# Loading and splitting the first expert's weights during routing, with the weight buffers shared between the route and experts phases

A Trainium2 kernel in raw Bass, reviewed for correctness before it was run.

## The reference

~~~python
import jax, jax.numpy as jnp
from jax import lax
import numpy as np
D_MODEL = 1024
BATCH = 1
SEQ = 4096
DEPTH = 2
N_A_LAYERS = DEPTH // 2
N_B_LAYERS = DEPTH - N_A_LAYERS
POOL_WINDOWS = (2, 4, 8, 16)
N_POOL_GROUPS = len(POOL_WINDOWS)
POOL_GROUP = D_MODEL // N_POOL_GROUPS
MAX_POOL = max(POOL_WINDOWS)
HEAD_DIM = 64
N_Q_HEADS = D_MODEL // HEAD_DIM
N_KV_HEADS = 4
Q_PER_KV = N_Q_HEADS // N_KV_HEADS
WINDOW = 128
BLOCK = 128
ROPE_THETA = 10000.0
N_GROUPS = 4
EXPERTS_PER_GROUP = 8
N_EXPERTS = N_GROUPS * EXPERTS_PER_GROUP
TOP_K_IN_GROUP = 2
D_EXPERT = 512
PLE_DIM = 256
EPS = 1e-6
kernel_name = 'yoco_pool_swa_sink_hier_moe_ple'
def rmsnorm(x, g):
    xf = x.astype(jnp.float32)
    y = xf * lax.rsqrt(jnp.mean(xf * xf, axis=-1, keepdims=True) + EPS)
    return (y * g.astype(jnp.float32)).astype(x.dtype)
def rope_tables(positions):
    inv = ROPE_THETA ** (-jnp.arange(0, HEAD_DIM, 2, dtype=jnp.float32) / HEAD_DIM)
    ang = positions.astype(jnp.float32)[..., None] * inv
    return jnp.cos(ang)[:, :, None, :], jnp.sin(ang)[:, :, None, :]
def apply_rope(x, cos, sin):
    xf = x.astype(jnp.float32)
    x1, x2 = jnp.split(xf, 2, axis=-1)
    out = jnp.concatenate([x1 * cos - x2 * sin, x2 * cos + x1 * sin], axis=-1)
    return out.astype(x.dtype)
def pool_mixer(hn, w_pool, scale):
    B, S, D = hn.shape
    xg = hn.reshape(B, S, N_POOL_GROUPS, POOL_GROUP).astype(jnp.float32)
    c = jnp.cumsum(xg, axis=1)
    c = jnp.pad(c, ((0, 0), (MAX_POOL, 0), (0, 0), (0, 0)))
    t = jnp.arange(S)
    means = []
    for gi, w in enumerate(POOL_WINDOWS):
        win_sum = c[:, MAX_POOL:, gi] - c[:, MAX_POOL - w:MAX_POOL - w + S, gi]
        cnt = jnp.minimum(t + 1, w).astype(jnp.float32)
        means.append(win_sum / cnt[None, :, None])
    d = (jnp.stack(means, axis=2) - xg).astype(hn.dtype)
    y = jnp.einsum('bsgc,gce->bsge', d, w_pool).reshape(B, S, D)
    return y * scale
def shared_kv(h, g_kv, w_k, w_v, cos, sin):
    B, S, _ = h.shape
    hn = rmsnorm(h, g_kv)
    k = apply_rope((hn @ w_k).reshape(B, S, N_KV_HEADS, HEAD_DIM), cos, sin)
    v = (hn @ w_v).reshape(B, S, N_KV_HEADS, HEAD_DIM)
    return k, v
def banded_blocks(t, nb):
    B = t.shape[0]
    tp = jnp.pad(t, ((0, 0), (BLOCK, 0), (0, 0), (0, 0)))
    tb = tp.reshape(B, nb + 1, BLOCK, N_KV_HEADS, HEAD_DIM)
    return jnp.concatenate([tb[:, :-1], tb[:, 1:]], axis=2)
def swa_sink_attention(hn, w_q, w_o, sinks, k, v, cos, sin):
    B, S, D = hn.shape
    nb = S // BLOCK
    q = apply_rope((hn @ w_q).reshape(B, S, N_Q_HEADS, HEAD_DIM), cos, sin)
    q = (q * (HEAD_DIM ** -0.5)).reshape(B, nb, BLOCK, N_KV_HEADS, Q_PER_KV, HEAD_DIM)
    kb = banded_blocks(k, nb)
    vb = banded_blocks(v, nb)
    s = jnp.einsum('bnqkgd,bnjkd->bnkgqj', q, kb).astype(jnp.float32)
    i = jnp.arange(BLOCK)[:, None]
    j = jnp.arange(2 * BLOCK)[None, :]
    rel = i + BLOCK - j
    band = (rel >= 0) & (rel < WINDOW)
    valid = (jnp.arange(nb)[:, None, None] > 0) | (j >= BLOCK)[None]
    mask = (band[None] & valid)[None, :, None, None]
    s = jnp.where(mask, s, -jnp.inf)
    sink = sinks.astype(jnp.float32).reshape(1, 1, N_KV_HEADS, Q_PER_KV, 1, 1)
    m = jnp.maximum(jnp.max(s, axis=-1, keepdims=True), sink)
    e = jnp.exp(s - m)
    pr = (e / (jnp.sum(e, axis=-1, keepdims=True) + jnp.exp(sink - m))).astype(vb.dtype)
    o = jnp.einsum('bnkgqj,bnjkd->bnqkgd', pr, vb).reshape(B, S, N_Q_HEADS * HEAD_DIM)
    return o @ w_o
def hierarchical_moe(hn, w_grp, b_grp, w_exp_r, b_exp_r, w_gate, w_up, w_down):
    B, S, D = hn.shape
    T = B * S
    xt = hn.reshape(T, D)
    gl = (xt @ w_grp).astype(jnp.float32) + b_grp.astype(jnp.float32)
    gp = jax.nn.softmax(gl, axis=-1)
    pg, gsel = lax.top_k(gp, 1)
    el = ((xt @ w_exp_r).astype(jnp.float32) + b_exp_r.astype(jnp.float32))
    el = el.reshape(T, N_GROUPS, EXPERTS_PER_GROUP)
    el_sel = jnp.take_along_axis(el, gsel[:, :, None], axis=1)[:, 0]
    top_logit, eidx = lax.top_k(el_sel, TOP_K_IN_GROUP)
    gates = pg * jax.nn.softmax(top_logit, axis=-1)
    expert_id = gsel * EXPERTS_PER_GROUP + eidx
    flat_e = expert_id.reshape(-1)
    flat_tok = jnp.repeat(jnp.arange(T, dtype=jnp.int32), TOP_K_IN_GROUP)
    flat_g = gates.reshape(-1)
    order = jnp.argsort(flat_e)
    stok = flat_tok[order]
    sg = flat_g[order]
    group_sizes = jnp.bincount(flat_e, length=N_EXPERTS).astype(jnp.int32)
    xs = xt[stok]
    a = jax.nn.silu(lax.ragged_dot(xs, w_gate, group_sizes)) * lax.ragged_dot(xs, w_up, group_sizes)
    y = lax.ragged_dot(a, w_down, group_sizes) * sg[:, None].astype(xs.dtype)
    out = jnp.zeros((T, D), y.dtype).at[stok].add(y)
    return out.reshape(B, S, D).astype(hn.dtype)
def per_layer_embedding(h, p_i, g_ple, w_ple_gate, w_ple_up):
    gate = jax.nn.sigmoid(rmsnorm(h, g_ple) @ w_ple_gate)
    return h + gate * (p_i @ w_ple_up)
def setup_inputs(seed: int = 0) -> dict:
    key = jax.random.key(seed)
    ks = jax.random.split(key, 32)
    f32 = jnp.float32
    def nrm(k, shape, scale):
        return jax.random.normal(k, shape, f32) * scale
    D = D_MODEL
    QD = N_Q_HEADS * HEAD_DIM
    KD = N_KV_HEADS * HEAD_DIM
    positions = (jnp.arange(SEQ, dtype=jnp.int32)[None, :]
                 + jax.random.randint(ks[2], (BATCH, 1), 0, 1024, dtype=jnp.int32))
    return {
        'x': nrm(ks[0], (BATCH, SEQ, D), 1.0),
        'p': nrm(ks[1], (DEPTH, BATCH, SEQ, PLE_DIM), 1.0),
        'positions': positions,
        'g_mix': 1.0 + nrm(ks[3], (DEPTH, D), 0.05),
        'g_ffn': 1.0 + nrm(ks[4], (DEPTH, D), 0.05),
        'pool_w': nrm(ks[5], (N_A_LAYERS, N_POOL_GROUPS, POOL_GROUP, POOL_GROUP), POOL_GROUP ** -0.5),
        'pool_scale': 1.0 + nrm(ks[6], (N_A_LAYERS, D), 0.1),
        'g_kv': 1.0 + nrm(ks[7], (D,), 0.05),
        'w_k': nrm(ks[8], (D, KD), D ** -0.5),
        'w_v': nrm(ks[9], (D, KD), D ** -0.5),
        'w_q': nrm(ks[10], (N_B_LAYERS, D, QD), D ** -0.5),
        'w_o': nrm(ks[11], (N_B_LAYERS, QD, D), QD ** -0.5),
        'sinks': nrm(ks[12], (N_B_LAYERS, N_Q_HEADS), 0.5),
        'w_group_router': nrm(ks[13], (DEPTH, D, N_GROUPS), D ** -0.5),
        'b_group_router': nrm(ks[14], (DEPTH, N_GROUPS), 0.01),
        'w_expert_router': nrm(ks[15], (DEPTH, D, N_EXPERTS), D ** -0.5),
        'b_expert_router': nrm(ks[16], (DEPTH, N_EXPERTS), 0.01),
        'w_exp_gate': nrm(ks[17], (DEPTH, N_EXPERTS, D, D_EXPERT), D ** -0.5),
        'w_exp_up': nrm(ks[18], (DEPTH, N_EXPERTS, D, D_EXPERT), D ** -0.5),
        'w_exp_down': nrm(ks[19], (DEPTH, N_EXPERTS, D_EXPERT, D), D_EXPERT ** -0.5),
        'g_ple': 1.0 + nrm(ks[20], (DEPTH, D), 0.05),
        'w_ple_gate': nrm(ks[21], (DEPTH, D, D), D ** -0.5),
        'w_ple_up': nrm(ks[22], (DEPTH, PLE_DIM, D), 0.5 * PLE_DIM ** -0.5),
        'g_final': 1.0 + nrm(ks[23], (D,), 0.05),
    }
def reference(x, p, positions, g_mix, g_ffn, pool_w, pool_scale, g_kv, w_k, w_v, w_q, w_o, sinks,
              w_group_router, b_group_router, w_expert_router, b_expert_router,
              w_exp_gate, w_exp_up, w_exp_down, g_ple, w_ple_gate, w_ple_up, g_final):
    cos, sin = rope_tables(positions)
    h = x
    k_sh = None
    v_sh = None
    for i in range(DEPTH):
        hn = rmsnorm(h, g_mix[i])
        if i < N_A_LAYERS:
            h = h + pool_mixer(hn, pool_w[i], pool_scale[i])
        else:
            jb = i - N_A_LAYERS
            h = h + swa_sink_attention(hn, w_q[jb], w_o[jb], sinks[jb], k_sh, v_sh, cos, sin)
        h = h + hierarchical_moe(rmsnorm(h, g_ffn[i]), w_group_router[i], b_group_router[i],
                                 w_expert_router[i], b_expert_router[i],
                                 w_exp_gate[i], w_exp_up[i], w_exp_down[i])
        h = per_layer_embedding(h, p[i], g_ple[i], w_ple_gate[i], w_ple_up[i])
        if i == N_A_LAYERS - 1:
            k_sh, v_sh = shared_kv(h, g_kv, w_k, w_v, cos, sin)
    return rmsnorm(h, g_final)
_drawn_inputs = setup_inputs
def setup_inputs(seed=0):
    import zlib
    import numpy as np
    out = dict(_drawn_inputs(seed))
    spreads = {}
    factors = {'g_kv': 4.008,
     'sinks': 24.594,
     'b_group_router': 3.15,
     'b_expert_router': 2.951,
     'g_ple': 5.188}
    for name, (base, spread) in spreads.items():
        noise = np.random.default_rng([zlib.crc32(name.encode()), seed]).standard_normal(out[name].shape)
        drawn = base * np.exp(spread * noise) if base else spread * noise
        out[name] = __import__('jax').numpy.asarray(drawn.astype(out[name].dtype))
    for name, factor in factors.items():
        out[name] = (out[name] * factor).astype(out[name].dtype)
    return out
~~~

## The kernel before

This version passed the check below.

Parts that the change does not touch are left out, as marked.

~~~python
from contextlib import ExitStack
import numpy as np
import concourse.bass as bass
from concourse import mybir
F32 = mybir.dt.float32
BF16 = mybir.dt.bfloat16
I32 = mybir.dt.int32
U32 = mybir.dt.uint32
ALU = mybir.AluOpType
ACT = mybir.ActivationFunctionType
AX_X = mybir.AxisListType.X
P = 128
D = 1024
T = 4096
NT = T // P
KD = D // P
WINDOWS = (2, 4, 8, 16)
POOL_GROUP = D // len(WINDOWS)
TAIL = max(WINDOWS)
HEAD = 64
NQ = 16
NKV = 4
KVW = NKV * HEAD
NGRP = 4
EPG = 8
NE = NGRP * EPG
NLOG = NGRP + NE
F = 512
KF = F // P
PLE = 256
KPLE = PLE // P
EPS = 1e-6
NEG = -1.0e30
MAX_TILES = 2 * NT + NE
WCHUNK = 2048
NCHUNK = 3 * D * F // P // WCHUNK
POOL_CHUNKS = 3
CT = 3
CW = CT * P
MIN_WIDTH = 64
Y_TILES = MAX_TILES + CT
MAX_CHUNKS = 2 * ((MAX_TILES + (CT - 1) * NE + 2 * CT - 1) // (2 * CT))
Y_OPEN = 2
DOWN_OPEN = 1
A_OPEN = 1
THIRD = 171.0
FAR = float(2 ** 20)
INV_FREQ = (np.float32(10000.0) ** (-np.arange(0, HEAD, 2, dtype=np.float32) / np.float32(HEAD))).astype(np.float32)
# ... lines 49 to 54 left out
class Mem:
# ... lines 56 to 58 left out
    def sb(self, name, shape, dt=F32):
        return self.stack.enter_context(self.nc.sbuf_tensor(f"{self.tag}_{name}", shape, dt))
    def ps(self, name, shape, dt=F32):
        return self.stack.enter_context(self.nc.psum_tensor(f"{self.tag}_ps_{name}", shape, dt))
    def sem(self, name):
        return self.nc.alloc_semaphore(f"{self.tag}_{name}")
# ... lines 65 to 73 left out
def constants_phase(nc, C):
    with ExitStack() as stack:
# ... lines 76 to 123 left out
        def _(dve):
# ... lines 125 to 133 left out
            for g, w in enumerate(WINDOWS):
                dve.scalar_tensor_tensor(out=C.band[:, g, :], in0=keep[:, g, :], scalar=1.0 / w, in1=C.ident[:],
                                         op0=ALU.mult, op1=ALU.subtract).then_inc(band_ready, 1)
                dve.tensor_tensor(band_first[:, g, :], inv_count[:, g, :], C.ident[:],
                                  ALU.subtract).then_inc(band_ready, 1)
            dve.tensor_copy(C.band_prev[:], band_prev[:])
            dve.wait_ge(band_ready, 15)
            dve.tensor_copy(C.band_first[:, 0], band_first[:]).then_inc(band_ready, 1)
            dve.wait_ge(band_ready, 16)
            dve.tensor_tensor(C.band_first[:, 1], band_first[:], C.band_first[:, 0], ALU.subtract)
def load_router(nc, sp, A, m_wr, m_bias, layer, loaded):
    with nc.allow_non_contiguous_dma(reason="router columns, once"):
        sp.dma_start(m_wr[:, :, 0:NGRP],
                     A["w_group_router"][layer].rearrange("(k p) n -> p k n", p=P)).then_inc(loaded, 16)
        sp.dma_start(m_wr[:, :, NGRP:NLOG],
                     A["w_expert_router"][layer].rearrange("(k p) n -> p k n", p=P)).then_inc(loaded, 16)
        sp.dma_start(m_bias[:, 0:NGRP], row(A["b_group_router"][layer])).then_inc(loaded, 16)
        sp.dma_start(m_bias[:, NGRP:NLOG], row(A["b_expert_router"][layer])).then_inc(loaded, 16)
def pool_phase(nc, A, C):
    RING = 4
    with ExitStack() as stack:
# ... lines 155 to 189 left out
        block = stack.enter_context(nc.Block())
        def steps(eng, step):
            for s in range(-2, RING):
                step(s, s % RING)
# ... lines 194 to 201 left out
        def _(sp):
# ... lines 203 to 212 left out
            def step(s, r):
# ... lines 214 to 216 left out
                if has(s - 1):
# ... lines 218 to 220 left out
                    sp.dma_start(spare_t[s - 1 + (Y_TILES - NT)], zeros[:]).then_inc(spare_filled, 16)
                    sp.wait_ge(lo_done, s)
                    sp.dma_start(row_t[s - 1], hrow[u][:]).then_inc(row_stored[u], 16)
            steps(sp, step)
# ... lines 225 to 243 left out
        def _(act):
            def step(s, r):
                if has(s - 2):
                    act.wait_ge(T_done, s - 1)
                    wait(act, log_done, s - 2)
                    act.activation(hnT[:], ps_T[:], ACT.Copy).then_inc(hnT_done, 1)
                if has(s):
                    act.wait_ge(pool_done, s + 1)
                    wait(act, mix_done, s)
                    act.activation(pooled[:], ps_pool[:], ACT.Copy).then_inc(pooled_done, 1)
                if has(s - 1):
                    act.wait_ge(h1_done, s)
                    wait(act, ssh_done, s - 1)
                    act.activation(junk_h[:], h1[(r - 1) % 2][:], ACT.Square, accum_out=ssh[:]).then_inc(ssh_done, 1)
                if has(s + 1):
                    i = (r + 1) % RING
                    act.wait_ge(rsx_done, s + 2)
                    wait(act, pool_done, s - 1)
                    act.activation(xn[i][:, 0, :], x[i][:], ACT.Copy, scale=rsx[:, i:i + 1]).then_inc(xh_done, 1)
                if has(s - 1):
                    u = (r - 1) % 2
                    act.wait_ge(hn_done, s)
                    wait(act, row_stored[u], done(s - 3, u) if has(s - 3) else 0)
                    act.activation(hrow[u][:, 0:D], hn[:], ACT.Copy).then_inc(hi_done, 1)
                if has(s + 2):
                    i = (r + 2) % RING
# ... lines 270 to 274 left out
        def _(dve):
# ... lines 276 to 282 left out
            def step(s, r):
                if isinstance(s, int) and s == 0:
                    weights()
                if has(s - 1):
                    u = (r - 1) % 2
                    dve.wait_ge(mix_done, s)
                    wait(dve, h1_stored[u], done(s - 3, u) if has(s - 3) else 0)
                    dve.tensor_tensor(h1[u][:], ps_mix[:], x[(r - 1) % RING][:], ALU.add).then_inc(h1_done, 1)
                    dve.wait_ge(ssh_done, s)
# ... lines 292 to 297 left out
                if has(s - 1):
                    dve.wait_ge(rsh_done, s)
                    wait(dve, T_done, s - 1)
                    wait(dve, lo_done, s - 1)
                    dve.scalar_tensor_tensor(out=hn[:], in0=h1[u][:], scalar=rsh[:, 0:1], in1=g_ffn[:],
                                             op0=ALU.mult, op1=ALU.mult).then_inc(hn_done, 1)
                if has(s + 1):
                    i = (r + 1) % RING
                    dve.wait_ge(xh_done, s + 2)
                    dve.scalar_tensor_tensor(out=xn[i][:, 1, :], in0=x[i][:], scalar=rsx[:, i:i + 1], in1=xn[i][:, 0, :],
                                             op0=ALU.mult, op1=ALU.subtract).then_inc(xl_done, 1)
                if has(s - 1):
                    dve.wait_ge(hi_done, s)
                    dve.wait_ge(hn_done, s)
                    dve.tensor_tensor(hrow[u][:, D:2 * D], hn[:], hrow[u][:, 0:D], ALU.subtract).then_inc(lo_done, 1)
                if has(s + 2):
                    i = (r + 2) % RING
# ... lines 315 to 349 left out
                    for k in range(KD):
                        g, kk = divmod(k, POOL_GROUP // P)
                        mm = pe.matmul(ps_mix[:, g * POOL_GROUP:(g + 1) * POOL_GROUP], pooled[:, k, :], wpool[:, k, :],
                                       start=kk == 0, stop=kk == POOL_GROUP // P - 1)
                    mm.then_inc(mix_done, 1)
                if has(s - 1):
                    pe.wait_ge(hn_done, s)
                    wait(pe, hnT_done, s - 1)
                    for k in range(KD):
                        mm = pe.transpose(ps_T[:, k, :], hn[:, k * P:(k + 1) * P], C.ident[:])
                    mm.then_inc(T_done, 1)
            steps(pe, step)
def route_phase(nc, C, layer):
    with ExitStack() as stack:
        m = Mem(nc, f"rt{layer}", stack)
        gl = m.sb("gl", [P, NT, 8])
        gmax = m.sb("gmax", [P, NT, 8])
        gidx = m.sb("gidx", [P, NT, 8], U32)
        gsel = m.sb("gsel", [P, NT])
        pen = m.sb("pen", [P, NT, NGRP])
        ex = m.sb("ex", [P, NT, NGRP])
        esum = m.sb("esum", [P, NT])
        el = m.sb("el", [P, NT, NE])
        emax = m.sb("emax", [P, NT, 8])
        eidx = m.sb("eidx", [P, NT, 8], U32)
# ... lines 375 to 397 left out
        hi_f = m.sb("hi_f", [P, 2 * NT])
        B = 8
        is_lo = [m.sb(f"is_lo{c}", [P, B, P], BF16) for c in (0, 1)]
        is_hi = [m.sb(f"is_hi{c}", [P, B, MAX_TILES], BF16) for c in (0, 1)]
        token = [m.sb(f"token{c}", [P, B, 2, MAX_TILES], BF16) for c in (0, 1)]
        part = m.sb("part", [P, 2, MAX_TILES])
        ps_before = m.ps("before", [P, NT, NE])
        ps_total = m.ps("total", [P, NT, NE])
        ps_token = m.ps("token", [P, 512])
        ps_chunk = m.ps("chunk", [1, 3, P])
        s, e_in, e_out, ranked, summed, hot_done, token_done, listed, chunk_mm = m.sems(
            "dve_step exp_in exp_out ranked summed hot_done token_done listed chunk_mm")
        block = stack.enter_context(nc.Block())
        @block.scalar
        def _(act):
            act.wait_ge(e_in, 1)
            act.activation(ex[:], ex[:], ACT.Exp).then_inc(e_out, 1)
            act.wait_ge(e_in, 2)
            act.activation(ediff[:], ediff[:], ACT.Exp).then_inc(e_out, 1)
        @block.tensor
        def _(pe):
            pe.wait_ge(ranked, 1)
            for h in (0, 1):
                tt = slice(h * NT // 2, (h + 1) * NT // 2)
                pe.matmul(ps_before[:, tt, :], C.before[:], both[:, tt, :], start=True, stop=True)
                mm = pe.matmul(ps_total[:, tt, :], C.ones[:], both[:, tt, :], start=True, stop=True)
            mm.then_inc(summed, 1)
            pe.wait_ge(listed, 1)
            for c in range(3):
                mm = pe.matmul(ps_chunk[0:1, c, :], per_chunk[:, c:c + 1], C.ident[:], start=True, stop=True)
# ... lines 428 to 436 left out
        def _(dve):
# ... lines 438 to 442 left out
            L = C.logits
# ... lines 444 to 451 left out
            dve.tensor_tensor(ex[:], gl[:, :, 0:NGRP], gmax[:, :, 0:1].to_broadcast([P, NT, NGRP]),
                              ALU.subtract).then_inc(e_in, 1)
            link(dve.tensor_copy(gsel[:], gidx[:, :, 0]))
            link(dve.tensor_tensor(pen[:], C.iota[:, 0:NGRP].unsqueeze(1).to_broadcast([P, NT, NGRP]),
# ... lines 456 to 465 left out
            link(dve.memset(C.zero[:], 0.0))
            dve.tensor_tensor(ediff[:], emax[:, :, 1], emax[:, :, 0], ALU.subtract).then_inc(e_in, 1)
            for c in (0, 1):
                link(dve.tensor_copy(esel[:, c, :], eidx[:, :, c]))
# ... lines 470 to 556 left out
                link(dve.tensor_tensor(token[w][:, :, 1, :], is_hi[w][:],
                                       C.iota[:, t0:t0 + B].unsqueeze(2).to_broadcast([P, B, MAX_TILES]), ALU.mult))
                dve.sem_inc(hot_done, 1)
            dve.wait_ge(token_done, 2 * NT // B)
            link(dve.tensor_copy(part[:].rearrange("p a b -> p (a b)"), ps_token[:, 0:2 * MAX_TILES]))
            link(dve.scalar_tensor_tensor(out=part[:, 0, :], in0=part[:, 1, :], scalar=float(P), in1=part[:, 0, :],
                                          op0=ALU.mult, op1=ALU.add))
            dve.memset(C.slot_token[:, MAX_TILES:MAX_TILES + 2 * CT], 0)
            dve.tensor_copy(C.slot_token[:, 0:MAX_TILES], part[:, 0, :])
            dve.wait_ge(chunk_mm, 1)
            link(dve.tensor_copy(C.chunks[:, 0:3, :], ps_chunk[:]))
            link(dve.tensor_tensor(C.chunks[:, 3, 0:P - 1], C.chunks[:, 0, 1:P], C.chunks[:, 0, 0:P - 1], ALU.subtract))
def experts_phase(nc, A, C, layer):
    with ExitStack() as stack:
        m = Mem(nc, f"ex{layer}", stack)
        raw = m.sb("raw", [P, NCHUNK, WCHUNK])
        w_hi = [m.sb(f"w_hi{u}", [P, NCHUNK * WCHUNK], BF16) for u in (0, 1)]
        w_lo = [m.sb(f"w_lo{u}", [P, NCHUNK * WCHUNK], BF16) for u in (0, 1)]
        token = m.sb("token", [P, CT], I32)
        xrow = [m.sb(f"xrow{t}", [P, 2 * D], BF16) for t in range(CT)]
        xT = m.sb("xT", [P, 2, KD, CW], BF16)
        silu = [m.sb(f"silu{i}", [P, CW]) for i in (0, 1)]
        a32 = m.sb("a32", [P, CW])
        aT = m.sb("aT", [P, 2, KF, CW], BF16)
        y = m.sb("y", [P, CT, D])
        ps_gate = [m.ps(f"gate{i}", [P, 512]) for i in (0, 1)]
        ps_up = [m.ps(f"up{i}", [P, 512]) for i in (0, 1)]
        ps_y = [m.ps(f"y{n}", [P, 512]) for n in (0, 1)]
        raw_loaded = [m.sem(f"raw_loaded{c}") for c in range(NCHUNK)]
        hi_done, pool_lo, dve_lo, token_done, token_seen, gathered, gather_seen, xT_turned, all_stored = m.sems(
            "hi_done pool_lo dve_lo token_done token_seen gathered gather_seen xT_turned all_stored")
        gate_mm, up_mm, silu_done, a_mul, a_done, down_mm, y_done, y_stored = m.sems(
            "gate_mm up_mm silu_done a_mul a_done down_mm y_done y_stored")
        halves = "l e (h k p) n -> (l e h) p k n"
        src = [A[n].rearrange(halves, p=P, k=WCHUNK // w) for n, w in (("w_exp_gate", F), ("w_exp_up", F), ("w_exp_down", D))]
        y_t = C.y_rows.rearrange("(t p) d -> t p d", p=P)
        block = stack.enter_context(nc.Block())
        def table(eng, kind, q, low, high):
            at = slice(q, q + 1) if isinstance(q, int) else bass.ds(q, 1)
            return eng.value_load(C.chunks[0:1, kind, at], min_val=low, max_val=high)
        def chunks(eng, chunk):
            full = eng.value_load(C.full_pairs[0:1, 0:1], min_val=NE // 2 - 1, max_val=MAX_CHUNKS // 2 - 1)
            with eng.Fori(0, full) as i:
                for u in (0, 1):
                    chunk(2 * i + u, u, True, True)
            chunk(2 * full, 0, True, False)
            chunk(2 * full + 1, 1, False, False)
            return full
        def wait_split(eng, q, c):
            if c < POOL_CHUNKS:
                eng.wait_ge(pool_lo, POOL_CHUNKS * q + c + 1)
            else:
                eng.wait_ge(dve_lo, (NCHUNK - POOL_CHUNKS) * q + c - POOL_CHUNKS + 1)
        def lo_part(eng, q, u, c, lo_done):
            eng.wait_ge(hi_done, NCHUNK * q + c + 1)
            w = slice(c * WCHUNK, (c + 1) * WCHUNK)
            eng.tensor_tensor(w_lo[u][:, w], raw[:, c, :], w_hi[u][:, w], ALU.subtract).then_inc(lo_done, 1)
        @block.sync
        def _(sp):
            def load(q, c, e):
                part, half = divmod(c, 2)
                ap = src[part][layer * 2 * NE + 2 * e + half]
                sp.dma_start(raw[:, c, :].rearrange("p (k n) -> p k n", k=WCHUNK // (D if part == 2 else F)),
                             ap).then_inc(raw_loaded[c], 16)
            def turn_x():
                for t in range(CT):
                    sp.dma_start(xT[:, :, :, t * P:(t + 1) * P].rearrange("p h k n -> p (h k) n"), xrow[t][:],
                                 transpose=True).then_inc(xT_turned, 16)
            def chunk(q, u, follows, refill):
                if refill:
                    e = table(sp, 2, q + 2, 0, NE - 1)
                    for c in range(NCHUNK):
                        wait_split(sp, q + 1, c)
                        load(q + 2, c, e)
                first = table(sp, 0, q, 0, MAX_TILES)
                tiles = table(sp, 3, q, 1, CT)
                if follows:
                    sp.wait_ge(gathered, 16 * CT * (q + 1) + 16 * CT)
                    sp.sem_inc(gather_seen, 1)
                    sp.wait_ge(up_mm, KF * q + KF)
                    sp.sem_inc(gather_seen, 1)
                    turn_x()
                with sp.Fori(0, tiles) as j:
                    sp.wait_ge(y_done, 2 * (first + j) + 2 + Y_OPEN)
                    sp.dma_start(y_t[first + j], y[:, bass.ds(j, 1), :].rearrange("p o d -> p (o d)")).then_inc(y_stored, 16)
            e = table(sp, 2, 0, 0, NE - 1)
            for c in range(NCHUNK):
                load(0, c, e)
            sp.wait_ge(gathered, 16 * CT)
            turn_x()
            e = table(sp, 2, 1, 0, NE - 1)
            for c in range(NCHUNK):
                wait_split(sp, 0, c)
                load(1, c, e)
            full = chunks(sp, chunk)
            stored = table(sp, 0, 2 * full + 2, 1, MAX_TILES + 1)
            sp.wait_ge(y_stored, stored * 16 + Y_OPEN)
            sp.sem_inc(all_stored, 1)
        @block.scalar
        def _(act):
            act.sem_inc(down_mm, DOWN_OPEN)
            def hi_part(q, u, c):
                act.wait_ge(raw_loaded[c], 16 * q + 16)
                act.activation(w_hi[u][:, c * WCHUNK:(c + 1) * WCHUNK], raw[:, c, :], ACT.Copy).then_inc(hi_done, 1)
            def chunk(q, u, follows, refill):
                if follows:
                    first = table(act, 0, q, 0, MAX_TILES)
                    act.wait_ge(down_mm, first * 2 + DOWN_OPEN)
                    for c in (4, 5):
                        hi_part(q + 1, 1 - u, c)
                for f in range(KF):
                    act.wait_ge(gate_mm, KF * q + f + 1)
                    act.wait_ge(a_mul, KF * q + f + 1)
                    act.activation(silu[f % 2][:], ps_gate[f % 2][:, 0:CW], ACT.Silu).then_inc(silu_done, 1)
                if refill:
                    act.wait_ge(up_mm, KF * q + KF)
                    for c in range(4):
                        hi_part(q + 2, u, c)
            for c in range(NCHUNK):
                hi_part(0, 0, c)
            for c in range(4):
                hi_part(1, 1, c)
            chunks(act, chunk)
        @block.gpsimd
        def _(pool):
            def gather(q):
                first = table(pool, 0, q, 0, MAX_TILES + 1)
                pool.tensor_copy(token[:], C.slot_token[:, bass.ds(first, CT)]).then_inc(token_done, 1)
                pool.wait_ge(token_done, q + 1)
                pool.sem_inc(token_seen, 1)
                for t in range(CT):
                    pool.indirect_dma_start(xrow[t][:], None, C.hn_rows,
                                            bass.IndirectOffsetOnAxis(ap=token[:, t:t + 1], axis=0)).then_inc(gathered, 16)
            def chunk(q, u, follows, refill):
                if refill:
                    for c in range(POOL_CHUNKS):
                        lo_part(pool, q + 2, u, c, pool_lo)
                    pool.wait_ge(xT_turned, 16 * CT * (q + 2))
                    gather(q + 2)
            gather(0)
            for c in range(POOL_CHUNKS):
                lo_part(pool, 0, 0, c, pool_lo)
            pool.wait_ge(xT_turned, 16 * CT)
            gather(1)
            for c in range(POOL_CHUNKS):
                lo_part(pool, 1, 1, c, pool_lo)
            chunks(pool, chunk)
        @block.vector
        def _(dve):
            for i in (0, 1):
                dve.memset(ps_gate[i][:, 0:CW], 0.0).then_inc(silu_done, 1)
                dve.memset(ps_up[i][:, 0:CW], 0.0).then_inc(a_mul, 1)
            dve.sem_inc(y_done, Y_OPEN)
            dve.sem_inc(a_done, A_OPEN)
            dve.sem_inc(y_stored, Y_OPEN)
            def gated(q, f):
# ... lines 713 to 718 left out
                dve.wait_ge(a_mul, n + 3)
                dve.tensor_tensor(aT[:, 1, f, :], a32[:], aT[:, 0, f, :], ALU.subtract).then_inc(a_done, 1)
            def chunk(q, u, follows, refill):
                for f in range(KF):
                    gated(q, f)
                    if follows and f < NCHUNK - POOL_CHUNKS:
                        lo_part(dve, q + 1, 1 - u, POOL_CHUNKS + f, dve_lo)
                first = table(dve, 0, q, 0, MAX_TILES)
                dve.wait_ge(y_stored, first * 16 + Y_OPEN)
                with dve.Fori(0, table(dve, 3, q, 1, CT)) as j:
                    for n in (0, 1):
                        dve.wait_ge(down_mm, 2 * (first + j) + n + 1 + DOWN_OPEN)
                        dve.tensor_copy(y[:, bass.ds(j, 1), 512 * n:512 * n + 512].rearrange("p o d -> p (o d)"),
                                        ps_y[n][:]).then_inc(y_done, 1)
            for c in range(POOL_CHUNKS, NCHUNK):
                lo_part(dve, 0, 0, c, dve_lo)
            chunks(dve, chunk)
        @block.tensor
        def _(pe):
            width = pe.shape_register(0)
            def into_f(ps, u, part, f):
                out = ps[:, 0:CW].shape_from_register(width)
                for j in range(KD):
                    at = (part * KD + j) * F + f * P
                    hi, lo = (w[u][:, at:at + P] for w in (w_hi, w_lo))
                    x_hi, x_lo = (xT[:, h, j, :].shape_from_register(width) for h in (0, 1))
                    pe.matmul(out, hi, x_hi, start=j == 0, stop=False)
                    pe.matmul(out, hi, x_lo, start=False, stop=False)
                    mm = pe.matmul(out, lo, x_hi, start=False, stop=j == KD - 1)
                return mm
            def chunk(q, u, follows, refill):
                first = table(pe, 0, q, 0, MAX_TILES)
                pe.move_shape([width], [[(1, table(pe, 1, q, MIN_WIDTH, CW))]])
                pe.wait_ge(xT_turned, 16 * CT * q + 16 * CT)
                for c in range(2):
                    wait_split(pe, q, c)
                for f in range(KF):
# ... lines 756 to 759 left out
                        for c in (2, 3):
                            wait_split(pe, q, c)
                    pe.wait_ge(a_mul, n + 1)
                    into_f(ps_up[f % 2], u, 1, f).then_inc(up_mm, 1)
                wait_split(pe, q, NCHUNK - 1)
                with pe.Fori(0, table(pe, 3, q, 1, CT)) as j:
                    at = bass.ds(j * P, P)
                    for n in (0, 1):
                        pe.wait_ge(y_done, 2 * (first + j) + n - 1 + Y_OPEN)
                        for f in range(KF):
                            pe.wait_ge(a_done, KF * q + f + 1 + A_OPEN)
                            w = slice(2 * KD * F + f * D + n * 512, 2 * KD * F + f * D + (n + 1) * 512)
                            mm = mm3(pe, ps_y[n][:], aT[:, 0, f, at], aT[:, 1, f, at], w_hi[u][:, w], w_lo[u][:, w],
                                     f == 0, f == KF - 1)
                        mm.then_inc(down_mm, 1)
            chunks(pe, chunk)
def split_weights(nc, C, tag, gains, jobs):
    depth = 4
    with ExitStack() as stack:
        m = Mem(nc, tag, stack)
        width = max(job[2].shape[1] for job in jobs)
        raw = [m.sb(f"raw{i}", [P, width]) for i in range(depth)]
        raw_loaded = [m.sem(f"raw_loaded{i}") for i in range(depth)]
        gain_loaded, gain_done, hi_done, lo_done = m.sems("gain_loaded gain_done hi_done lo_done")
        block = stack.enter_context(nc.Block())
        @block.sync
        def _(sp):
# ... lines 787 to 789 left out
            for n, (sources, _, hi, _) in enumerate(jobs):
                wait(sp, lo_done, n - depth + 1)
                for parts, rows in sources:
                    sp.dma_start(raw[n % depth][parts, 0:hi.shape[1]], rows).then_inc(raw_loaded[n % depth], 16)
        loads = [0] * depth
        landed = []
# ... lines 796 to 799 left out
        def _(act):
            wait(act, gain_done, len(gains))
            for n, (_, gain, hi, _) in enumerate(jobs):
                act.wait_ge(raw_loaded[n % depth], landed[n])
                act.activation(hi, raw[n % depth][:, 0:hi.shape[1]], ACT.Copy,
                               scale=1.0 if gain is None else gain).then_inc(hi_done, 1)
        @block.vector
        def _(dve):
# ... lines 808 to 811 left out
            for n, (_, gain, hi, lo) in enumerate(jobs):
                dve.wait_ge(hi_done, n + 1)
                src = raw[n % depth][:, 0:hi.shape[1]]
                dve.scalar_tensor_tensor(out=lo, in0=src, scalar=1.0 if gain is None else gain, in1=hi,
                                         op0=ALU.mult, op1=ALU.subtract).then_inc(lo_done, 1)
def rotary_tables(nc, A, C, cos, sin):
    magic = float(1.5 * 2 ** 23)
# ... lines 819 to 826 left out
    with ExitStack() as stack:
# ... lines 828 to 844 left out
        def _(dve):
# ... lines 846 to 863 left out
            dve.tensor_scalar(sin[:], sin[:], edge, -edge, ALU.min, ALU.max).then_inc(ready, 1)
def combine_phase(nc, A, C, layer, out):
    qkv = layer == 0
    with ExitStack() as stack:
# ... lines 868 to 934 left out
        block = stack.enter_context(nc.Block())
        def steps(eng, step):
            step(-2, 0, True, False, False, False)
            step(-1, 1, True, True, False, False)
# ... lines 939 to 947 left out
        def _(sp):
            if not qkv:
                sp.dma_start(g_final[:], row(A["g_final"])).then_inc(g_loaded, 16)
            def turn(dst, src, sem):
                sp.dma_start(dst[:].rearrange("p h k n -> p (h k) n"), src[:].rearrange("p h d -> p (h d)"),
                             transpose=True).then_inc(sem, 16)
            def step(s, u, load, head, mid_, tail):
                v = 1 - u
                if tail and qkv:
# ... lines 957 to 1004 left out
        def _(pool):
            def step(s, u, load, head, mid_, tail):
                if load:
                    t = s + 2
                    wait(pool, h2_done, t - 1)
                    at = slice(t, t + 1) if isinstance(t, int) else bass.ds(t, 1)
                    pool.tensor_copy(slot[u][:], C.slot_row[:, :, at].rearrange("p c t -> p (c t)")).then_inc(slot_done, 1)
                    pool.wait_ge(slot_done, t + 1)
                    pool.sem_inc(slot_seen, 1)
                    for c, y in enumerate((y0, y1)):
                        pool.indirect_dma_start(y[u][:], None, C.y_rows,
                                                bass.IndirectOffsetOnAxis(ap=slot[u][:, c:c + 1], axis=0)).then_inc(y_ld[u], 16)
                if head:
                    pool.wait_ge(ms2_done, s + 2)
                    wait(pool, xl_done, s + 1)
                    pool.tensor_tensor(rs2[:], ms2[:], C.minus_half[:], ALU.pow).then_inc(rs2_done, 1)
                if mid_:
                    pool.wait_ge(ms3_done, s + 1)
                    wait(pool, x3l_done if qkv else o_done, s)
                    pool.tensor_tensor(rs3[:], ms3[:], C.minus_half[:], ALU.pow).then_inc(rs3_done, 1)
            steps(pool, step)
        @block.scalar
        def _(act):
            def step(s, u, load, head, mid_, tail):
                v = 1 - u
                if head:
                    t = s + 1
                    act.wait_ge(p_ld[v], done(t, v))
                    wait(act, p_turned if qkv else x_mm, 16 * t if qkv else t)
                    act.activation(ph[:, 0, :], p_in[v][:], ACT.Copy).then_inc(ph_done, 1)
                    act.wait_ge(h2_done, t + 1)
                    wait(act, ss3_done, s)
# ... lines 1037 to 1217 left out
def attention_phase(nc, A, C):
    NP = NQ // 2
    HALF = NP // 2
    with ExitStack() as stack:
# ... lines 1222 to 1237 left out
        W = 2 * P
        score = [m.sb(f"score{c}", [P, 2, W + 1]) for c in range(NP)]
        ER = 4
# ... lines 1241 to 1330 left out
        def _(pool):
# ... lines 1332 to 1334 left out
            def heads(t, c):
                pool.wait_ge(rden_done, pairs(t, c))
                wait(pool, pT_turned[c % ER], turns(t, c - ER))
                pool.tensor_tensor(pr[c % ER][:, 0, :, :], ex[c % ER][:, :, 0:W],
                                   rden[:, 2 * c:2 * c + 2].unsqueeze(2).to_broadcast([P, 2, W]), ALU.mult).then_inc(ph_done, 1)
            def step(s, u, load, nxt, cur, prev, prev2):
                for c in range(NP):
                    if c == 7 and prev:
# ... lines 1343 to 1351 left out
        def _(act):
# ... lines 1353 to 1360 left out
            def out_hi(t, jj):
                act.wait_ge(pv_mm, 2 * t + jj + 1)
                wait(act, wo_mm, 2 * t)
                act.activation(oT[:, 0, HALF * jj:HALF * jj + HALF, :], ps_o[:, jj, :].rearrange("p (i n) -> p i n", i=HALF),
                               ACT.Copy).then_inc(oh_done, 1)
            def step(s, u, load, nxt, cur, prev, prev2):
                v = 1 - u
                for c in range(NP):
                    if c == 0 and prev2:
                        act.wait_ge(hn_done, s - 1)
                        wait(act, row_st[u], done(s - 4, u) if not isinstance(s, int) or s >= 4 else 0)
                        act.activation(hrow[u][:, 0:D], hn[:], ACT.Copy).then_inc(hi_done, 1)
                    if c == 0 and prev2:
                        act.wait_ge(hnT_mm, s - 1)
                        wait(act, log_mm, s - 2)
                        act.activation(hnT[:], ps_x[:], ACT.Copy).then_inc(hnT_done, 1)
                    if c == 2 and prev:
                        out_hi(s - 1, 1)
                    if c == 1 and cur:
# ... lines 1380 to 1382 left out
                        vin = kv_in[u][:, KVW:2 * KVW].rearrange("p (j e) -> p j e", e=HEAD)
                        act.activation(vp[u][:, 0, :, :], vin, ACT.Copy).then_inc(vh_done, 1)
                    if c == 6 and prev:
                        act.wait_ge(h4_done, 2 * s)
                        wait(act, ss_done, s - 1)
                        act.activation(junk[:], h4[v][:], ACT.Square, accum_out=ss[:]).then_inc(ss_done, 1)
                    if c == 6 and nxt:
                        act.wait_ge(turn_mm, s + 2)
                        wait(act, s_mm, NP * (s + 1))
                        act.activation(qT[:], ps_x[:], ACT.Copy).then_inc(qT_done, 1)
                    if c == 7 and cur:
                        out_hi(s, 0)
# ... lines 1395 to 1400 left out
        def _(dve):
# ... lines 1402 to 1427 left out
            def out_lo(t, jj):
                dve.wait_ge(oh_done, 2 * t + jj + 1)
                h = slice(HALF * jj, HALF * jj + HALF)
                dve.tensor_tensor(oT[:, 1, h, :], ps_o[:, jj, :].rearrange("p (i n) -> p i n", i=HALF), oT[:, 0, h, :],
                                  ALU.subtract).then_inc(ol_done, 1)
            def residual(t, par, n):
                c = slice(512 * n, 512 * n + 512)
                dve.wait_ge(wo_mm, 2 * t + n + 1)
                dve.wait_ge(h3_ld[par], done(t, par))
                if n == 0:
                    wait(dve, h4_st[par], done(t - 2, par) if not isinstance(t, int) or t >= 2 else 0)
                dve.tensor_tensor(h4[par][:, c], ps_x[:, c], h3[par][:, c], ALU.add).then_inc(h4_done, 1)
            def step(s, u, load, nxt, cur, prev, prev2):
                v = 1 - u
                for c in range(NP):
# ... lines 1443 to 1448 left out
                    if c == 2 and cur:
                        dve.wait_ge(vh_done, s + 1)
                        vin = kv_in[u][:, KVW:2 * KVW].rearrange("p (j e) -> p j e", e=HEAD)
                        dve.tensor_tensor(vp[u][:, 1, :, :], vin, vp[u][:, 0, :, :], ALU.subtract).then_inc(v_done, 1)
                    if c in (4, 5) and prev:
                        residual(s - 1, v, c - 4)
# ... lines 1455 to 1477 left out
                    if c == 0 and prev2:
                        dve.wait_ge(hi_done, s - 1)
                        dve.wait_ge(hn_done, s - 1)
                        dve.tensor_tensor(hrow[u][:, D:2 * D], hn[:], hrow[u][:, 0:D], ALU.subtract).then_inc(lo_done, 1)
                    if c == 7 and cur:
                        out_lo(s, 0)
# ... lines 1484 to 1490 left out
        def _(pe):
# ... lines 1492 to 1515 left out
            def project(n, jj):
# ... lines 1517 to 1520 left out
                return mm
            def step(s, u, load, nxt, cur, prev, prev2):
                v = 1 - u
                for c in range(NP):
# ... lines 1525 to 1572 left out
class Shared:
    def __init__(self, nc, stack):
# ... lines 1575 to 1592 left out
        self.chunks = m.sb("chunks", [1, 4, P], I32)
        self.full_pairs = m.sb("full_pairs", [1, 1], I32)
        dram = lambda name, shape, dt=F32: nc.dram_tensor(name, shape, dt, kind="Internal").ap()
        self.h_mid = dram("h_mid", [T, D])
        self.h_out = dram("h_out", [T, D])
        self.hn_rows = dram("hn_rows", [T, 2 * D], BF16)
        self.y_rows = dram("y_rows", [Y_TILES * P, D])
        self.q_rows = dram("q_rows", [T, D])
        self.kv_rows = dram("kv_rows", [T, 2 * KVW])
def build(nc, A, out, phases=None):
    with ExitStack() as stack:
        C = Shared(nc, stack)
        todo = [lambda: constants_phase(nc, C), lambda: pool_phase(nc, A, C), lambda: route_phase(nc, C, 0),
                lambda: experts_phase(nc, A, C, 0), lambda: combine_phase(nc, A, C, 0, out),
                lambda: attention_phase(nc, A, C), lambda: route_phase(nc, C, 1),
                lambda: experts_phase(nc, A, C, 1), lambda: combine_phase(nc, A, C, 1, out)]
        for n, phase in enumerate(todo):
            if phases is None or n in phases:
                phase()
_INS = ['x', 'p', 'positions', 'g_mix', 'g_ffn', 'pool_w', 'pool_scale', 'g_kv', 'w_k', 'w_v', 'w_q', 'w_o', 'sinks',
        'w_group_router', 'b_group_router', 'w_expert_router', 'b_expert_router',
        'w_exp_gate', 'w_exp_up', 'w_exp_down', 'g_ple', 'w_ple_gate', 'w_ple_up', 'g_final']
def kernel(**inputs):
    import concourse.bacc as bacc
    from concourse.bass_utils import run_bass_kernel_spmd
    nc = bacc.Bacc("TRN2", target_bir_lowering=False, num_devices=1)
    arrays, A = {}, {}
    for name in _INS:
        arrays[f"in_{name}"] = a = np.ascontiguousarray(inputs[name])
        A[name] = nc.dram_tensor(f"in_{name}", a.shape, mybir.dt.from_np(a.dtype), kind="ExternalInput").ap()
    out = nc.dram_tensor("out", [1, T, D], F32, kind="ExternalOutput").ap()
# ... lines 1624 to 1627 left out
~~~

## The change

The first chunk of the experts phase always belongs to expert 0, so its weights do not depend on the routing result. The change adds an `ExpertWeights` object that owns the raw buffer and the first hi/lo pair. It keeps them alive across the route and experts phases and uses the otherwise idle SP, ScalarE and GpSimd queues during routing to load and split those weights. The experts phase then starts with chunk 0 ready, opens its split semaphores at one chunk's worth, and begins by loading chunk 1.

~~~diff
--- before.py
+++ after.py
@@ -358,9 +358,33 @@
                     for k in range(KD):
                         mm = pe.transpose(ps_T[:, k, :], hn[:, k * P:(k + 1) * P], C.ident[:])
                     mm.then_inc(T_done, 1)
             steps(pe, step)
-def route_phase(nc, C, layer):
+class ExpertWeights:
+    def __init__(self, nc, A, layer, stack):
+        m = Mem(nc, f"ew{layer}", stack)
+        self.raw = m.sb("raw", [P, NCHUNK, WCHUNK])
+        self.hi = [m.sb("hi0", [P, NCHUNK * WCHUNK], BF16)]
+        self.lo = [m.sb("lo0", [P, NCHUNK * WCHUNK], BF16)]
+        self.layer = layer
+        halves = "l e (h k p) n -> (l e h) p k n"
+        self.src = [A[n].rearrange(halves, p=P, k=WCHUNK // w)
+                    for n, w in (("w_exp_gate", F), ("w_exp_up", F), ("w_exp_down", D))]
+    def load(self, sp, c, e):
+        part, half = divmod(c, 2)
+        return sp.dma_start(self.raw[:, c, :].rearrange("p (k n) -> p k n", k=WCHUNK // (D if part == 2 else F)),
+                            self.src[part][self.layer * 2 * NE + 2 * e + half])
+    def split_hi(self, act, u, c):
+        return act.activation(self.hi[u][:, c * WCHUNK:(c + 1) * WCHUNK], self.raw[:, c, :], ACT.Copy)
+    def split_lo(self, eng, u, c):
+        w = slice(c * WCHUNK, (c + 1) * WCHUNK)
+        return eng.tensor_tensor(self.lo[u][:, w], self.raw[:, c, :], self.hi[u][:, w], ALU.subtract)
+def moe_phase(nc, A, C, layer):
+    with ExitStack() as stack:
+        W = ExpertWeights(nc, A, layer, stack)
+        route_phase(nc, C, W, layer)
+        experts_phase(nc, C, W, layer)
+def route_phase(nc, C, W, layer):
     with ExitStack() as stack:
         m = Mem(nc, f"rt{layer}", stack)
         gl = m.sb("gl", [P, NT, 8])
         gmax = m.sb("gmax", [P, NT, 8])
@@ -406,13 +430,31 @@
         ps_token = m.ps("token", [P, 512])
         ps_chunk = m.ps("chunk", [1, 3, P])
         s, e_in, e_out, ranked, summed, hot_done, token_done, listed, chunk_mm = m.sems(
             "dve_step exp_in exp_out ranked summed hot_done token_done listed chunk_mm")
+        raw_loaded = [m.sem(f"raw_loaded{c}") for c in range(NCHUNK)]
+        w_hi_done = m.sem("w_hi_done")
         block = stack.enter_context(nc.Block())
+        @block.sync
+        def _(sp):
+            for c in range(NCHUNK):
+                W.load(sp, c, 0).then_inc(raw_loaded[c], 16)
+        @block.gpsimd
+        def _(pool):
+            for c in range(NCHUNK):
+                pool.wait_ge(w_hi_done, c + 1)
+                W.split_lo(pool, 0, c)
         @block.scalar
         def _(act):
+            def w_hi(c):
+                act.wait_ge(raw_loaded[c], 16)
+                W.split_hi(act, 0, c).then_inc(w_hi_done, 1)
+            for c in range(NCHUNK // 2):
+                w_hi(c)
             act.wait_ge(e_in, 1)
             act.activation(ex[:], ex[:], ACT.Exp).then_inc(e_out, 1)
+            for c in range(NCHUNK // 2, NCHUNK):
+                w_hi(c)
             act.wait_ge(e_in, 2)
             act.activation(ediff[:], ediff[:], ACT.Exp).then_inc(e_out, 1)
         @block.tensor
         def _(pe):
@@ -565,14 +607,13 @@
             dve.tensor_copy(C.slot_token[:, 0:MAX_TILES], part[:, 0, :])
             dve.wait_ge(chunk_mm, 1)
             link(dve.tensor_copy(C.chunks[:, 0:3, :], ps_chunk[:]))
             link(dve.tensor_tensor(C.chunks[:, 3, 0:P - 1], C.chunks[:, 0, 1:P], C.chunks[:, 0, 0:P - 1], ALU.subtract))
-def experts_phase(nc, A, C, layer):
+def experts_phase(nc, C, W, layer):
     with ExitStack() as stack:
         m = Mem(nc, f"ex{layer}", stack)
-        raw = m.sb("raw", [P, NCHUNK, WCHUNK])
-        w_hi = [m.sb(f"w_hi{u}", [P, NCHUNK * WCHUNK], BF16) for u in (0, 1)]
-        w_lo = [m.sb(f"w_lo{u}", [P, NCHUNK * WCHUNK], BF16) for u in (0, 1)]
+        W.hi.append(m.sb("w_hi1", [P, NCHUNK * WCHUNK], BF16))
+        W.lo.append(m.sb("w_lo1", [P, NCHUNK * WCHUNK], BF16))
         token = m.sb("token", [P, CT], I32)
         xrow = [m.sb(f"xrow{t}", [P, 2 * D], BF16) for t in range(CT)]
         xT = m.sb("xT", [P, 2, KD, CW], BF16)
         silu = [m.sb(f"silu{i}", [P, CW]) for i in (0, 1)]
@@ -586,10 +627,8 @@
         hi_done, pool_lo, dve_lo, token_done, token_seen, gathered, gather_seen, xT_turned, all_stored = m.sems(
             "hi_done pool_lo dve_lo token_done token_seen gathered gather_seen xT_turned all_stored")
         gate_mm, up_mm, silu_done, a_mul, a_done, down_mm, y_done, y_stored = m.sems(
             "gate_mm up_mm silu_done a_mul a_done down_mm y_done y_stored")
-        halves = "l e (h k p) n -> (l e h) p k n"
-        src = [A[n].rearrange(halves, p=P, k=WCHUNK // w) for n, w in (("w_exp_gate", F), ("w_exp_up", F), ("w_exp_down", D))]
         y_t = C.y_rows.rearrange("(t p) d -> t p d", p=P)
         block = stack.enter_context(nc.Block())
         def table(eng, kind, q, low, high):
             at = slice(q, q + 1) if isinstance(q, int) else bass.ds(q, 1)
@@ -608,17 +647,13 @@
             else:
                 eng.wait_ge(dve_lo, (NCHUNK - POOL_CHUNKS) * q + c - POOL_CHUNKS + 1)
         def lo_part(eng, q, u, c, lo_done):
             eng.wait_ge(hi_done, NCHUNK * q + c + 1)
-            w = slice(c * WCHUNK, (c + 1) * WCHUNK)
-            eng.tensor_tensor(w_lo[u][:, w], raw[:, c, :], w_hi[u][:, w], ALU.subtract).then_inc(lo_done, 1)
+            W.split_lo(eng, u, c).then_inc(lo_done, 1)
         @block.sync
         def _(sp):
-            def load(q, c, e):
-                part, half = divmod(c, 2)
-                ap = src[part][layer * 2 * NE + 2 * e + half]
-                sp.dma_start(raw[:, c, :].rearrange("p (k n) -> p k n", k=WCHUNK // (D if part == 2 else F)),
-                             ap).then_inc(raw_loaded[c], 16)
+            def load(c, e):
+                W.load(sp, c, e).then_inc(raw_loaded[c], 16)
             def turn_x():
                 for t in range(CT):
                     sp.dma_start(xT[:, :, :, t * P:(t + 1) * P].rearrange("p h k n -> p (h k) n"), xrow[t][:],
                                  transpose=True).then_inc(xT_turned, 16)
@@ -626,9 +661,9 @@
                 if refill:
                     e = table(sp, 2, q + 2, 0, NE - 1)
                     for c in range(NCHUNK):
                         wait_split(sp, q + 1, c)
-                        load(q + 2, c, e)
+                        load(c, e)
                 first = table(sp, 0, q, 0, MAX_TILES)
                 tiles = table(sp, 3, q, 1, CT)
                 if follows:
                     sp.wait_ge(gathered, 16 * CT * (q + 1) + 16 * CT)
@@ -638,27 +673,25 @@
                     turn_x()
                 with sp.Fori(0, tiles) as j:
                     sp.wait_ge(y_done, 2 * (first + j) + 2 + Y_OPEN)
                     sp.dma_start(y_t[first + j], y[:, bass.ds(j, 1), :].rearrange("p o d -> p (o d)")).then_inc(y_stored, 16)
-            e = table(sp, 2, 0, 0, NE - 1)
-            for c in range(NCHUNK):
-                load(0, c, e)
+            e = table(sp, 2, 1, 0, NE - 1)
+            load(0, e)
             sp.wait_ge(gathered, 16 * CT)
             turn_x()
-            e = table(sp, 2, 1, 0, NE - 1)
-            for c in range(NCHUNK):
-                wait_split(sp, 0, c)
-                load(1, c, e)
+            for c in range(1, NCHUNK):
+                load(c, e)
             full = chunks(sp, chunk)
             stored = table(sp, 0, 2 * full + 2, 1, MAX_TILES + 1)
             sp.wait_ge(y_stored, stored * 16 + Y_OPEN)
             sp.sem_inc(all_stored, 1)
         @block.scalar
         def _(act):
             act.sem_inc(down_mm, DOWN_OPEN)
+            act.sem_inc(hi_done, NCHUNK)
             def hi_part(q, u, c):
-                act.wait_ge(raw_loaded[c], 16 * q + 16)
-                act.activation(w_hi[u][:, c * WCHUNK:(c + 1) * WCHUNK], raw[:, c, :], ACT.Copy).then_inc(hi_done, 1)
+                act.wait_ge(raw_loaded[c], 16 * q)
+                W.split_hi(act, u, c).then_inc(hi_done, 1)
             def chunk(q, u, follows, refill):
                 if follows:
                     first = table(act, 0, q, 0, MAX_TILES)
                     act.wait_ge(down_mm, first * 2 + DOWN_OPEN)
@@ -671,10 +704,8 @@
                 if refill:
                     act.wait_ge(up_mm, KF * q + KF)
                     for c in range(4):
                         hi_part(q + 2, u, c)
-            for c in range(NCHUNK):
-                hi_part(0, 0, c)
             for c in range(4):
                 hi_part(1, 1, c)
             chunks(act, chunk)
         @block.gpsimd
@@ -692,11 +723,10 @@
                     for c in range(POOL_CHUNKS):
                         lo_part(pool, q + 2, u, c, pool_lo)
                     pool.wait_ge(xT_turned, 16 * CT * (q + 2))
                     gather(q + 2)
+            pool.sem_inc(pool_lo, POOL_CHUNKS)
             gather(0)
-            for c in range(POOL_CHUNKS):
-                lo_part(pool, 0, 0, c, pool_lo)
             pool.wait_ge(xT_turned, 16 * CT)
             gather(1)
             for c in range(POOL_CHUNKS):
                 lo_part(pool, 1, 1, c, pool_lo)
@@ -729,19 +759,18 @@
                     for n in (0, 1):
                         dve.wait_ge(down_mm, 2 * (first + j) + n + 1 + DOWN_OPEN)
                         dve.tensor_copy(y[:, bass.ds(j, 1), 512 * n:512 * n + 512].rearrange("p o d -> p (o d)"),
                                         ps_y[n][:]).then_inc(y_done, 1)
-            for c in range(POOL_CHUNKS, NCHUNK):
-                lo_part(dve, 0, 0, c, dve_lo)
+            dve.sem_inc(dve_lo, NCHUNK - POOL_CHUNKS)
             chunks(dve, chunk)
         @block.tensor
         def _(pe):
             width = pe.shape_register(0)
             def into_f(ps, u, part, f):
                 out = ps[:, 0:CW].shape_from_register(width)
                 for j in range(KD):
                     at = (part * KD + j) * F + f * P
-                    hi, lo = (w[u][:, at:at + P] for w in (w_hi, w_lo))
+                    hi, lo = (w[u][:, at:at + P] for w in (W.hi, W.lo))
                     x_hi, x_lo = (xT[:, h, j, :].shape_from_register(width) for h in (0, 1))
                     pe.matmul(out, hi, x_hi, start=j == 0, stop=False)
                     pe.matmul(out, hi, x_lo, start=False, stop=False)
                     mm = pe.matmul(out, lo, x_hi, start=False, stop=j == KD - 1)
@@ -768,9 +797,9 @@
                         pe.wait_ge(y_done, 2 * (first + j) + n - 1 + Y_OPEN)
                         for f in range(KF):
                             pe.wait_ge(a_done, KF * q + f + 1 + A_OPEN)
                             w = slice(2 * KD * F + f * D + n * 512, 2 * KD * F + f * D + (n + 1) * 512)
-                            mm = mm3(pe, ps_y[n][:], aT[:, 0, f, at], aT[:, 1, f, at], w_hi[u][:, w], w_lo[u][:, w],
+                            mm = mm3(pe, ps_y[n][:], aT[:, 0, f, at], aT[:, 1, f, at], W.hi[u][:, w], W.lo[u][:, w],
                                      f == 0, f == KF - 1)
                         mm.then_inc(down_mm, 1)
             chunks(pe, chunk)
 def split_weights(nc, C, tag, gains, jobs):
@@ -1601,12 +1630,12 @@
         self.kv_rows = dram("kv_rows", [T, 2 * KVW])
 def build(nc, A, out, phases=None):
     with ExitStack() as stack:
         C = Shared(nc, stack)
-        todo = [lambda: constants_phase(nc, C), lambda: pool_phase(nc, A, C), lambda: route_phase(nc, C, 0),
-                lambda: experts_phase(nc, A, C, 0), lambda: combine_phase(nc, A, C, 0, out),
-                lambda: attention_phase(nc, A, C), lambda: route_phase(nc, C, 1),
-                lambda: experts_phase(nc, A, C, 1), lambda: combine_phase(nc, A, C, 1, out)]
+        todo = [lambda: constants_phase(nc, C), lambda: pool_phase(nc, A, C), lambda: moe_phase(nc, A, C, 0),
+                lambda: combine_phase(nc, A, C, 0, out),
+                lambda: attention_phase(nc, A, C), lambda: moe_phase(nc, A, C, 1),
+                lambda: combine_phase(nc, A, C, 1, out)]
         for n, phase in enumerate(todo):
             if phases is None or n in phases:
                 phase()
 _INS = ['x', 'p', 'positions', 'g_mix', 'g_ffn', 'pool_w', 'pool_scale', 'g_kv', 'w_k', 'w_v', 'w_q', 'w_o', 'sinks',
~~~

## The check

The check is the build for the chip, then a run in the instruction-level simulator with its race detector on. The run must end, and the outputs must be finite and agree with the reference within bounds. The ways it can end:

A. it passes
B. a data race: two accesses to the same memory (SBUF, PSUM or DRAM) that nothing orders, a PSUM bank conflict among them
C. a semaphore race: a wait that different increments can meet, or an increment or clear that is not ordered with a wait and can change what the wait sees
D. deadlock or hang: instructions wait on each other for ever, whether the build finds the cycle, the simulator stops, or the run times out
E. NaN or inf turns up in an output or on the way
F. wrong values: finite, but they differ from the reference by more than the check allows
G. a read of memory that was never written or still holds another tile's data, or an access out of bounds
H. the build refuses the kernel: no space, an operand or instruction that the hardware rules do not allow, or a check of the builder such as low-precision accumulation
I. the chip stops the program with an error

## The review, before the run

**Handing over `W.hi[0]`, `W.lo[0]` and `W.raw`.**
- In the route phase SP fills `raw[:, c]`. ScalarE waits `raw_loaded[c] >= 16`, and GpSimd waits `w_hi_done >= c + 1`. All six DMAs are waited for, so none outlives the block.
- The last `W.split_lo(pool, 0, c)` carries no increment; the block's end orders it before PE's reads and before the new `load(0, e)`.
- The kernel already relies on that. The constants phase ends with an unsignalled `dve.tensor_tensor(C.band_first[:, 1], ...)` read by later phases, and `C.slot_token` crosses the route/experts boundary the same way.

**Is chunk 0 expert 0?** `W.load(sp, c, 0)` replaces `table(sp, 2, 0, ...)`.
- `full_pairs` has minimum `NE // 2 - 1`, so there are always at least 32 chunks, and every chunk has at least one tile (`table(..., 3, q, 1, CT)`). That fits every expert owning a chunk, empty or not.
- `first` serves as the count of finished tiles, so chunks run in slot order.
- The table's construction is not shown, but with about 256 assignments per expert, expert 0 is not empty anyway.

**Semaphore counts, NCHUNK = 6.**
- `raw_loaded[c]` in experts is a fresh semaphore. Chunk 1's load brings 16 and chunk q's brings 16q, matching `wait_ge(raw_loaded[c], 16 * q)`.
- `hi_done` opens at 6. Chunk 1's c = 0..3 make 10, c = 4, 5 in chunk 0 make 12, and chunk 2's first four make 16. Each is `NCHUNK * q + c + 1`.
- `pool_lo` and `dve_lo` open at 3. PE's chunk 0 waits (1..3) are met at once, and SP's `wait_split(sp, 1, c)` needs 4..6.
- Each opening increment comes from the engine that makes the later ones, earlier in its program, so no other increment can meet a wait early. `y_done` already opens with a jump of 2.
- `down_mm` is opened by ScalarE and raised by PE. DVE loses its early waits on ScalarE. PE still reaches `down_mm` only through `a_done`, hence `silu_done`, which follows ScalarE's opening.

**Dropped waits.** SP no longer waits for chunk 0's splits before loading chunk 1. Their readers of `raw` ended in the previous block.

**Deadlock.** In experts, SP's `load(0, e)` is free, then it waits for `gathered`. Pool's `gather(0)` depends on nothing from SP. Pool's chunk 1 splits come after `gather(1)` and need ScalarE, which needs only SP's loads. In route, ScalarE's copies before the exponentials wait only for DMAs.

**Reuse of earlier phases' SBUF.** `W.raw` is now written as routing begins. The earlier stores feed DRAM read later (`hn_rows`, the residual) or overwritten later (spare `y_rows`). The passing version therefore had to finish them inside their own phases, because their semaphores are local.

**Space.**
- During routing W holds 48 + 24 + 24 = 96 KiB per partition. The visible route tensors come to about 24 KiB, and the hidden ones are probably tens more. The SBUF page of the Trainium skill gives about 208 KiB usable, so this should fit.
- The experts phase holds exactly the same tensors as before, and the nested stacks release in order.

**Build details.** The static and the register expert index share one AP expression, `W.hi[1]` is appended before use, and names differ by tag. The route phase gains 7 semaphores per layer. `alloc_semaphore` shows no release, and the overall count against the 256 on the core, of which some are reserved, cannot be read from the excerpt.

**Numerics.** The split uses the same operations. Only the engine for c = 3..5 of the first chunk changes, from DVE to GpSimd, with the same subtract into bf16.

The place that deserves least trust is the resource budget (semaphores, and SBUF during routing). Next is the completion of the unsignalled last Pool split at the block's end.

A 86%, B 4%, C 2%, D 1%, E 0.5%, F 2%, G 0.5%, H 3.5%, I 0.5%

Forecast: A

## The result

The version failed with a semaphore race.

~~~text
SemaphoreRace: Activation (I-2791) increments semaphore 117:ex0_silu_done from 2 to 3 and is not ordered after PE (I-3738)'s wait for it >= 2, which can be met by DVE (I-3127) (incremented it to 2) and also by this update: on hardware the wait may pass after either.
~~~

## The repair

A later version passed the same check. Against the failing version:

~~~diff
--- before.py
+++ after.py
@@ -682,18 +682,20 @@
                 load(c, e)
             full = chunks(sp, chunk)
             stored = table(sp, 0, 2 * full + 2, 1, MAX_TILES + 1)
             sp.wait_ge(y_stored, stored * 16 + Y_OPEN)
             sp.sem_inc(all_stored, 1)
         @block.scalar
         def _(act):
             act.sem_inc(down_mm, DOWN_OPEN)
             act.sem_inc(hi_done, NCHUNK)
+            act.wait_ge(silu_done, 2)
+            act.wait_ge(a_mul, 2)
             def hi_part(q, u, c):
                 act.wait_ge(raw_loaded[c], 16 * q)
                 W.split_hi(act, u, c).then_inc(hi_done, 1)
             def chunk(q, u, follows, refill):
                 if follows:
                     first = table(act, 0, q, 0, MAX_TILES)
                     act.wait_ge(down_mm, first * 2 + DOWN_OPEN)
                     for c in (4, 5):
                         hi_part(q + 1, 1 - u, c)
~~~

## Why

`silu_done` has two kinds of producer. DVE opens it with the two `dve.memset(ps_gate[i][:, 0:CW], 0.0).then_inc(silu_done, 1)`, which take it to 1 and then 2. ScalarE adds one per `ACT.Silu` in `chunk`.

The increment from 2 to 3 is therefore the second memset's successor in the simulated order: ScalarE's first Silu, q = 0, f = 0. DVE's increment to 2 is the memset of `ps_gate[1]`.

PE's wait stands in lines left out. By analogy with `pe.wait_ge(a_mul, n + 1)`, a wait for 2 guards the gate matmul at f = 1, which writes `ps_gate[1]`. It is meant to say that `ps_gate[1]` has been cleared.

Before its first Silu, ScalarE waits for these things in the failing version:

- `raw_loaded[c]` for chunk 1. SP's loads of chunk 1 now wait for `gathered` at most, and nothing there comes from DVE.
- `down_mm >= 1`, which ScalarE opens itself.
- `gate_mm >= 1`, PE's gate matmul at f = 0. By the same reading, all it needs from DVE is `silu_done >= 1`.
- `a_mul >= 1`, the memset of `ps_up[0]`.

The memsets run in the order `ps_gate[0]`, `ps_up[0]`, `ps_gate[1]`, `ps_up[1]`. ScalarE is therefore ordered after the second, but not the third. If its increment came before DVE's second one, the count would reach 2 as 1 + 1, and PE's wait would no longer show that the memset of `ps_gate[1]` is done. That is the tool's "can be met by DVE (I-3127) ... and also by this update".

The old version had the order through a longer chain:

- DVE ran the memsets, then `lo_part(dve, 0, 0, c, dve_lo)` for c = 3..5.
- SP waited for those splits in `wait_split(sp, 0, c)` before `load(1, c, e)`. For c = 3 that is `dve_lo >= 1`.
- ScalarE's `hi_part(1, 1, 3)` waited for `raw_loaded[3] >= 32`, which is that load, before any Silu.

So every Silu followed all four memsets. The change removed DVE's chunk 0 splits and SP's waits on them. `dve.sem_inc(dve_lo, NCHUNK - POOL_CHUNKS)` replaces the count but not this chain.

The repair's `act.wait_ge(silu_done, 2)` restores the order directly. ScalarE has not yet incremented `silu_done` at that point, so only DVE's two memsets can meet the wait. Every Silu increment then follows both, and PE's wait for 2 can only mean that both memsets are done. This is a cure, not a silencing. It should not deadlock, because DVE's memsets stand first in its block with no wait before them.

`act.wait_ge(a_mul, 2)` reaches one memset further. In the lines shown only DVE increments `a_mul`, and its second increment follows the memset of `ps_gate[1]` in program order, so this wait also puts every Silu after that memset. The passing run shows both waits together, so whether either alone would pass is not run. Nothing else changes in the repair.

The evidence does not settle the exact text of PE's wait. The omitted gate matmul must lie in the lines left out at the head of the f loop, so it stands before PE's waits for c = 2 and 3, and the wait on `dve_lo` does not order the first Silu after the memsets.

## On a chip

By the code the harm is possible, though narrowly: if ScalarE's first Silu finished before DVE's second gate memset, PE could write into `ps_gate[1]` while DVE clears it, and the Trainium skill's PSUM page says such a meeting in one bank and quadrant raises a collision error and mostly drops the VectorE write. By the printed nesting PE appears by then to have also waited for c = 3, `dve_lo >= 1`, and `dve.sem_inc(dve_lo, NCHUNK - POOL_CHUNKS)` follows the memsets in DVE's program; the same page says that a sequencer's increment can fire while earlier instructions of its engine are still in flight. It is very unlikely in practice, because the memsets wait for nothing while the first Silu follows gathers, transposes and a whole gate product. No chip run is shown.

## The review in hindsight

The review wrote: "Each opening increment comes from the engine that makes the later ones, earlier in its program, so no other increment can meet a wait early." That holds for the three semaphores listed there, which the change newly opens. It was not asked of `silu_done`, which was already opened: DVE's memsets open it and ScalarE raises it.

On "Dropped waits" the review checked only data: "Their readers of `raw` ended in the previous block." It assumed that a wait on SP protects only the buffer being reloaded. The same wait also carried DVE's progress through SP and `raw_loaded` to ScalarE.

The review came close with `down_mm`, opened by ScalarE and raised by PE, and with "DVE loses its early waits on ScalarE". It did not ask the opposite question, what ScalarE loses from DVE.

Listing ScalarE's waits before its first Silu would have shown that `a_mul >= 1` reaches only the second of four memsets, while the increment to 2 sits on the third. Semaphore races got 2%, and least trust went to the resource budget.

## What to carry to other kernels

When a change removes a wait or a producing instruction, trace every order that passed through it to other engines, not only the buffer it guarded. For each semaphore that one engine opens and another raises, check that the second engine's first increment is ordered after the last opening increment. A wait for a count shows that a given increment has happened only if every set of increments that can reach that count includes it. Opening increments that look untouched can lose this order through an edit elsewhere.
